# A change to a kernel

A Trainium2 kernel in Tile for eight cores. Each change is traced through the code before it is run; then its result is given, and at the end why.

## The inputs

From the reference program:

~~~python
D_MODEL = 2048
BATCH = 1
SEQ = 1024
DEPTH = 1
CHUNK = 64
EPS = 1e-6
D_A = D_MODEL // 2
A_HEADS = 8
A_DK = D_A // A_HEADS
A_DV = D_A // A_HEADS
D_B = D_MODEL // 2
CONV_W = 3
N_BRANCH = 2
IN_SIZES = (D_A, D_A, D_A, D_A, D_B, D_B, D_B, D_B)
IN_COLS = sum(IN_SIZES)
kernel_name = "hgrn2_shortconv_gated_hybrid"
_drawn_inputs = setup_float32
def setup_float32(seed: int = 0) -> dict:
    key = jax.random.key(0)
    ks = jax.random.split(key, 16)
    f32 = jnp.float32
    nrm = lambda k, shape, scale: (jax.random.normal(k, shape, f32) * scale)
    return {
        "x": nrm(ks[0], (BATCH, SEQ, D_MODEL), 1.0),
        "c": nrm(ks[1], (BATCH, D_MODEL), 1.0),
        "w_ada": nrm(ks[2], (DEPTH, D_MODEL, 3 * D_MODEL), D_MODEL ** -0.5),
        "b_ada": nrm(ks[3], (DEPTH, 3 * D_MODEL), 0.02),
        "g_pre": 1.0 + nrm(ks[4], (DEPTH, D_MODEL), 0.02),
        "w_in": nrm(ks[5], (DEPTH, D_MODEL, IN_COLS), D_MODEL ** -0.5),
        "lb_logits": nrm(ks[6], (DEPTH + 1, D_A), 0.1),
        "g_head_a": 1.0 + nrm(ks[7], (DEPTH, A_DV), 0.02),
        "conv_w": nrm(ks[8], (DEPTH, CONV_W, D_B), CONV_W ** -0.5),
        "conv_b": nrm(ks[9], (DEPTH, D_B), 0.02),
        "w_up_a": nrm(ks[10], (DEPTH, D_A, D_MODEL), D_A ** -0.5),
        "w_up_b": nrm(ks[11], (DEPTH, D_B, D_MODEL), D_B ** -0.5),
        "w_merge": nrm(ks[12], (DEPTH, D_MODEL, N_BRANCH * D_MODEL), D_MODEL ** -0.5),
        "b_merge": nrm(ks[13], (DEPTH, N_BRANCH * D_MODEL), 0.02),
        "w_o": nrm(ks[14], (DEPTH, D_MODEL, D_MODEL), D_MODEL ** -0.5),
        "g_post": 1.0 + nrm(ks[15], (DEPTH, D_MODEL), 0.02),
    }
def setup_float32(seed=0):
    import zlib
    import numpy as np
    out = dict(_drawn_inputs(seed))
    spreads = {}
    factors = {'g_pre': 3.018,
     'lb_logits': 3.998,
     'g_head_a': 64.0,
     'conv_b': 37.842,
     'b_merge': 8.0,
     'g_post': 14.766}
    for name, (base, spread) in spreads.items():
        noise = np.random.default_rng([zlib.crc32(name.encode()), seed]).standard_normal(out[name].shape)
        drawn = base * np.exp(spread * noise) if base else spread * noise
        out[name] = __import__('jax').numpy.asarray(drawn.astype(out[name].dtype))
    for name, factor in factors.items():
        out[name] = (out[name] * factor).astype(out[name].dtype)
    return out
def setup_inputs():
    return {k: jnp.asarray(v).astype(jnp.bfloat16) for k, v in setup_float32(0).items()}
~~~

## The kernel

This version passes the check below.

~~~python
from concourse import mybir
import concourse.bass as bass
from concourse.libnrt import ArmIdentity, get_fabric
from concourse.masks import make_identity
BF = mybir.dt.bfloat16
F32 = mybir.dt.float32
U16 = mybir.dt.uint16
A = mybir.AluOpType
AF = mybir.ActivationFunctionType
G = [list(range(8))]
EPS = 1e-6
D = 2048
KT = 16
def input_shard_spec():
    ax = ("core_a", "core_b", "hbm")
    return {
        "w_up_a": (None, None, ax),
        "w_up_b": (None, None, ax),
        "g_head_a": (None, None),
    }
def kernel(tc, ins, outs):
    nc = tc.nc
    out = outs[0]
    x = ins["x"][0]
    w_ada = ins["w_ada"][0]
    w_in = ins["w_in"][0]
    w_merge = ins["w_merge"][0]
    w_o = ins["w_o"][0]
    pid = nc.sync.partition_id()
    with tc.sbuf_pool(name="sb", bufs=1) as sb, tc.sbuf_pool(name="wk", bufs=1) as wk, \
            tc.psum_pool(name="ps", bufs=1) as pp:
        def slot(i, shape, name, dt=BF):
            return sb.tile(shape, dt, name=name, tag=f"t{i}")
        def big(name, shape=None, dt=F32):
            return pp.tile(shape or [128, 512], dt, name=name, tag="big", bufs=4)
        def tr(name, shape, dt):
            return pp.tile(shape, dt, name=name, tag="tr", bufs=2)
        def sc(name, shape, dt=F32):
            return pp.tile(shape, dt, name=name, tag="sc", bufs=1)
        def ob(name, shape, dt=F32):
            return pp.tile(shape, dt, name=name, tag="ob", bufs=1)
        nosync = mybir.DependencyInfo(mybir.DependencyClass.NoSync, mybir.DependencyReason.DATA)
        sync = mybir.DependencyInfo(mybir.DependencyClass.Sync, mybir.DependencyReason.DATA)
        last = {}
        def keep(key, one):
            if key in last:
                tc.add_manual_dep(one.ins, last[key].ins.name, nosync, reason="issue order")
            last[key] = one
            return one
        def ld(out, in_):
            return keep("ld", nc.sync.dma_start(out=out, in_=in_))
        def ln_exp_tables():
            tc.add_manual_dep(nc.scalar.preload_act_table_set("natural_log_exp_and_others").ins, last["act"].ins.name, nosync,
                              reason="table order")
        def act(*a, **k):
            return keep("act", nc.scalar.activation(*a, **k))
        last["act"] = nc.scalar.preload_act_table_set("natural_log_exp_and_others")
        vec = sb.tile([16, 128], BF, name="vec")
        vecb = sb.tile([16, 128], BF, name="vecb")
        vecc = sb.tile([4, 128], BF, name="vecc")
        xr = [slot(12, [128, D], "xr0"), slot(13, [128, D], "xr1"), slot(14, [128, 512], "xr2"), slot(18, [128, D], "xr3")]
        nc.scalar.dma_start(out=vec[:, :], in_=ins["c"][0].rearrange("(r p) -> r p", p=128))
        for i in range(2):
            ld(xr[i][:], x[128 * i:128 * i + 128, :])
        ld(vecb[:, :], ins["g_pre"][0].rearrange("(r p) -> r p", p=128))
        ada = [slot(j, [128, 4, 512], f"ada{j}") for j in range(3)]
        ada += [slot(3, [128, 2, 512], "ada3"), slot(7, [128, 2, 512], "ada4")]
        ada_v = w_ada.rearrange("(k p) e -> p k e", p=128)
        ld(ada[0][:], ada_v[:, 0:4, bass.ds(pid * 512, 512)])
        ld(vecc[:, :], ins["b_ada"][0][bass.ds(pid * 512, 512)].rearrange("(r p) -> r p", p=128))
        for t, k in ((ada[1], 4), (ada[2], 8), (ada[3], 12), (ada[4], 14)):
            ld(t[:], ada_v[:, k:k + t.shape[1], bass.ds(pid * 512, 512)])
        def ada_k(k):
            return ada[k // 4][:, k % 4, :] if k < 12 else ada[k // 2 - 3][:, k % 2, :]
        for g in range(4):
            ld(xr[2][32 * g:32 * g + 32, :], x[256:512, 512 * g:512 * g + 512][bass.ds(pid * 32, 32), :])
        wm = [slot(8 + j, [128, 4, 2, 256], f"wm{j}") for j in range(4)]
        wm_v = w_merge.rearrange("(k p) (b e) -> p k b e", p=128, b=2)
        def after(load, event):
            tc.add_manual_dep(load.ins, event.ins.name, sync, reason="the exchange takes the DMA engines first")
            return load
        def load_wm(j, b):
            return ld(wm[j][:, :, b, :], wm_v[:, 4 * j:4 * j + 4, b, bass.ds(pid * 256, 256)])
        for j in range(2):
            load_wm(j, 0)
        ident = sb.tile([128, 128], BF, name="ident")
        make_identity(nc, ident[:])
        ones = sb.tile([128, 128], BF, name="ones")
        nc.gpsimd.memset(ones[:], 1.0)
        onef = wk.tile([128, 128], F32, name="onef", tag="b")
        nc.gpsimd.memset(onef[:], 1.0)
        eps = sb.tile([128, 1], F32, name="eps")
        nc.vector.memset(eps[:], EPS)
        pm = sb.tile([128, 128], F32, name="pm")
        nc.gpsimd.memset(pm[:], 0.0)
        for s in (-96, -64, -32, 0, 32, 64, 96):
            nc.gpsimd.affine_select(out=pm[:], in_=pm[:], compare_op=A.not_equal, fill=1.0, base=s,
                                    pattern=[[-1, 128]], channel_multiplier=1)
        pmb = sb.tile([128, 128], BF, name="pmb")
        nc.gpsimd.tensor_copy(pmb[:], pm[:])
        def dv(one):
            return keep("dve", one)
        vps = sc("vps", [128, 16], BF)
        nc.tensor.transpose(vps[:], vec[:], ident[0:16, 0:16])
        Vc = sb.tile([128, 16], F32, name="Vc")
        dv(nc.vector.tensor_copy(Vc[:], vps[:]))
        ce = sb.tile([128, 16], F32, name="ce")
        act(ce[:], Vc[:], AF.Exp, scale=-1.0)
        cd = sb.tile([128, 16], F32, name="cd")
        dv(nc.vector.tensor_scalar(cd[:], ce[:], 1.0, None, A.add))
        cr = sb.tile([128, 16], F32, name="cr")
        dv(nc.vector.reciprocal(cr[:], cd[:]))
        cs = sb.tile([128, 16, 2], BF, name="cs")
        dv(nc.vector.tensor_tensor(cs[:, :, 0], cr[:], Vc[:], A.mult))
        c2 = sb.tile([128, 16], F32, name="c2")
        dv(nc.vector.tensor_tensor(c2[:], cr[:], Vc[:], A.mult))
        dv(nc.vector.tensor_tensor(cs[:, :, 1], c2[:], cs[:, :, 0], A.subtract))
        xT = [big(f"xT{j}", [128, 4, 256], BF) for j in range(4)]
        for i in range(2):
            for k in range(KT):
                nc.tensor.transpose(xT[k // 4][:, k % 4, 128 * i:128 * i + 128], xr[i][:, 128 * k:128 * k + 128], ident[:])
        vpb = tr("vpb", [128, 16], BF)
        nc.tensor.transpose(vpb[:], vecb[:], ident[0:16, 0:16])
        V = sb.tile([128, 16], F32, name="V")
        nc.scalar.copy(V[:], vpb[:])
        facs = sb.tile([128, 32], F32, name="facs")
        nc.gpsimd.memset(facs[:, 0:16], 1.0)
        nc.gpsimd.tensor_copy(facs[:, 16:32], V[:])
        offs = sb.tile([128, 8], F32, name="offs")
        nc.gpsimd.memset(offs[:, 0:4], 0.0)
        nc.gpsimd.memset(offs[:, 4:8], 1.0)
        fac = sb.tile([128, 4], F32, name="fac")
        pool_pid = nc.gpsimd.partition_id()
        nc.gpsimd.tensor_copy(fac[:], facs[:, bass.ds(pool_pid * 4, 4)])
        off = sb.tile([128, 1], F32, name="off")
        nc.gpsimd.tensor_copy(off[:], offs[:, bass.ds(pool_pid, 1)])
        mps = ob("mps", [128, 4])
        def mps_part(lo, hi):
            for k in range(lo, hi):
                for c in range(4):
                    for p in range(2):
                        one = nc.tensor.matmul(mps[:, c:c + 1], ada_k(k)[:, 128 * c:128 * c + 128], cs[:, k, p:p + 1],
                                               start=(k == 0 and c == 0 and p == 0), stop=False, skip_group_check=True)
                        if k == lo and c == 0 and p == 0 and lo:
                            pe(one)
                if k == 0:
                    for c in range(4):
                        nc.tensor.matmul(mps[:, c:c + 1], vecc[:], ident[0:4, c:c + 1], start=False, stop=False,
                                         skip_group_check=True)
            return one
        one = mps_part(0, 1)
        last["pe"] = one
        dg = wk.tile([128, 4, 128], F32, name="dg", tag="lf")
        rps = sc("rps", [128, 449])
        Rt = wk.tile([128, 448], F32, name="Rt", tag="th")
        xR = sb.tile([128, KT, 256], F32, name="xR", tag="ys1")
        ss = [sb.tile([128, 1], F32, name=f"xss{i}") for i in range(4)]
        COL = [0, 128, 256, 384]
        ROWS = [128, 128, 128, 64]
        junks = [slot((15, 16, 17, 16)[i], [128, 512 if i == 2 else D], f"junk{i}") for i in range(4)]
        def sq(i):
            rows = ROWS[i]
            junk = junks[i]
            if i != 1:
                act(junk[0:rows, :], xr[i][0:rows, :], AF.Square, accum_out=ss[i][0:rows, :])
            else:
                dv(nc.vector.scalar_tensor_tensor(junk[0:rows, :], xr[i][0:rows, :], 1.0, xr[i][0:rows, :],
                                                  A.mult, A.mult, accum_out=ss[i][0:rows, :]))
        def rstd(i):
            rstd_a(i)
            rstd_b(i)
        xrs = {}
        def rstd_a(i):
            rows = ROWS[i]
            ln = sb.tile([128, 1], F32, name=f"xln{i}")
            total = ss[i]
            if i == 2:
                total = rps[:, 448:449]
                pe(nc.tensor.matmul(total, pm[:], ss[2][:], start=True, stop=True, skip_group_check=True))
            act(ln[0:rows, :], total[0:rows, :], AF.Ln, scale=1.0 / D, bias=eps[0:rows, :])
            rs = sb.tile([128, 1], F32, name=f"xrs{i}")
            act(rs[0:rows, :], ln[0:rows, :], AF.Exp, scale=-0.5)
            xrs[i] = rs
        def rstd_b(i):
            rstd_dg(i)
            rstd_mm(i)
        dgb = [wk.tile([128, 2, 128], BF, name=f"dgb{i}") for i in range(2)]
        def rstd_dg(i):
            rows, rs = ROWS[i], xrs[i]
            eye = ident[0:rows, 0:rows]
            if i < 2:
                dv(nc.vector.tensor_scalar(dg[0:rows, i, 0:rows], eye, rs[0:rows, 0:1], None, A.mult))
            else:
                hi, lo = (dgb[i - 2][0:rows, j, 0:rows] for j in range(2))
                dv(nc.vector.tensor_scalar(hi, eye, rs[0:rows, 0:1], None, A.mult))
                dv(nc.vector.scalar_tensor_tensor(lo, eye, rs[0:rows, 0:1], hi, A.mult, A.subtract))
        def rstd_mm(i):
            rows = ROWS[i]
            o = rps[:, COL[i]:COL[i] + rows]
            if i < 2:
                pe(nc.tensor.matmul(o, onef[0:rows, :], dg[0:rows, i, 0:rows], start=True, stop=True, skip_group_check=True))
            else:
                for j in range(2):
                    pe(nc.tensor.matmul(o, ones[0:rows, :], dgb[i - 2][0:rows, j, 0:rows], start=(j == 0), stop=(j == 1),
                                        skip_group_check=True))
        def pe(one):
            return keep("pe", one)
        xTo = [tr("xToA", [128, 4, 128], BF), tr("xToB", [128, KT, 64], BF)]
        xRo = [sb.tile([128, KT, 32], F32, name="xRoA", tag="ys0"), slot(15, [128, KT, 64], "xRoB", F32)]
        def own_t(i):
            rows = ROWS[2 + i]
            for k in range(4 if i == 0 else KT):
                pe(nc.tensor.transpose(xTo[i][:, k, :], xr[2 + i][0:rows, 128 * k:128 * k + 128], ident[0:rows, 0:rows]))
        def own_r(i):
            lo, rows = COL[2 + i], ROWS[2 + i]
            dv(nc.vector.tensor_copy(Rt[:, lo:lo + rows], rps[:, lo:lo + rows]))
            if i == 0:
                dv(nc.vector.tensor_tensor(xRo[0][:].rearrange("p (g j) t -> p g j t", g=4),
                                           xTo[0][:].rearrange("p j (g t) -> p g j t", g=4),
                                           Rt[:, lo:lo + 128].rearrange("p (g t) -> p g t", g=4).unsqueeze(2)
                                           .to_broadcast([128, 4, 4, 32]), A.mult))
            else:
                dv(nc.vector.tensor_tensor(xRo[1][:], xTo[1][:],
                                           Rt[:, lo:lo + rows].unsqueeze(1).to_broadcast([128, KT, rows]), A.mult))
        sq(0)
        sq(1)
        rstd(0)
        rstd(1)
        dv(nc.vector.tensor_copy(Rt[:, 0:256], rps[:, 0:256]))
        def xr_part(j):
            dv(nc.vector.tensor_tensor(xR[:, 4 * j:4 * j + 4, :], xT[j][:],
                                       Rt[:, 0:256].unsqueeze(1).to_broadcast([128, 4, 256]), A.mult))
        xs = slot(16, [128, 4, 256], "xs")
        keep("act", nc.scalar.copy(xs[:], xT[3][:]))
        nc.gpsimd.tensor_tensor(xR[:, 12:16, :], xs[:], Rt[:, 0:256].unsqueeze(1).to_broadcast([128, 4, 256]), A.mult)
        for j in range(2):
            xr_part(j)
        one = mps_part(1, KT)
        pe(one)
        mymod = sb.tile([128, 4], F32, name="mymod")
        mod_made = dv(nc.vector.scalar_tensor_tensor(mymod[:], mps[:], off[:, 0:1], fac[:], A.add, A.mult))
        xr_part(2)
        mod = sb.tile([128, 8, 4], F32, name="mod")
        with tc.collective(replica_groups=G, shared_outs=[mod[:]], sems=2) as mc:
            recv, sent = mc.sems
            inc = mc.remote_dma_broadcast_einops(mod[:], mymod[:], remote_sem=recv, repeat="R p f -> S p R f", local_sem=sent)
            mc.wait_inc(recv, inc, acquire=[mod[:]])
        after(load_wm(2, 0), mod_made)
        load_wm(3, 0)
        for j in range(4):
            load_wm(j, 1)
        warm = big("warm")
        def fill(n, w=512):
            for _ in range(n):
                pe(nc.tensor.matmul(warm[:, 0:w], ident[:], ada[2][:, 3, 0:w], start=True, stop=True))
        own_t(0)
        sq(2)
        fill(1, 384)
        rstd_a(2)
        fill(2)
        fill(1, 128)
        modf = mod[:].rearrange("p r f -> p (r f)")
        gs = modf[:, 16:32]
        hT = [sb.tile([128, 8, KT, 32], BF, name=f"hT{q}", tag=f"H{q}") for q in range(4)]
        h0v = hT[0][:].rearrange("p a b c -> p (a b c)").rearrange("p (k t) -> p k t", t=256)
        first = {(b, c): big(f"mps{b}{c}") for b in range(2) for c in range(2)}
        def merge_mm(ps, h, qq, b, ks):
            for k in ks:
                for c in range(2):
                    one = nc.tensor.matmul(ps[b, c][:, 256 * qq:256 * qq + 256], wm[k // 4][:, k % 4, b, 128 * c:128 * c + 128],
                                           hk(2 * h + qq, k), start=(k == 0), stop=(k == KT - 1))
            return one
        def hk(q, k):
            return h0v[:, k, :] if q == 0 else hT[q][:, :, k, :]
        for k in range(KT):
            if k in (1, 5, 8, 10):
                nc.gpsimd.tensor_scalar(h0v[:, k, :], xR[:, k, :], gs[:, k:k + 1], modf[:, k:k + 1], A.mult, A.add)
            elif k in (3, 6, 9, 11, 13):
                act(h0v[:, k, :], xR[:, k, :], AF.Identity, scale=gs[:, k:k + 1], bias=modf[:, k:k + 1])
            else:
                dv(nc.vector.tensor_scalar(h0v[:, k, :], xR[:, k, :], gs[:, k:k + 1], modf[:, k:k + 1], A.mult, A.add))
            if k == 2:
                rstd_dg(2)
                last["pe"] = pe(merge_mm(first, 0, 0, 0, range(0, 3)))
                rstd_mm(2)
            if k == 7:
                own_r(0)
        hown = sb.tile([128, 3, KT, 32], BF, name="hown", tag="xres")
        ht = wk.tile([128, KT, 32], F32, name="ht", tag="bm")
        for eng, lo, hi in ((nc.gpsimd, 8, KT), (nc.vector, 0, 8)):
            ks = slice(lo, hi)
            ht1 = eng.tensor_tensor(ht[:, ks], xRo[0][:, ks], gs[:, ks].unsqueeze(2).to_broadcast([128, hi - lo, 32]), A.mult)
            h_made = eng.tensor_tensor(hown[:, 0, ks], ht[:, ks], modf[:, lo:hi].unsqueeze(2).to_broadcast([128, hi - lo, 32]),
                                       A.add)
            if eng is nc.vector:
                dv(ht1)
                dv(h_made)
        mc.wait_inc(sent, nc.gpsimd.remote_dma_broadcast_local_sem_inc, acquire_for_writing=[mymod[:]], block_collective=True)
        def own_rows():
            own_t(1)
            rstd_mm(3)
            own_r(1)
        def own_h():
            for k in range(KT):
                o, i = hown[:, 1:3, k, :], xRo[1][:, k, :].rearrange("p (q t) -> p q t", q=2)
                if k % 2:
                    act(o, i, AF.Identity, scale=gs[:, k:k + 1], bias=modf[:, k:k + 1])
                else:
                    dv(nc.vector.tensor_scalar(o, i, gs[:, k:k + 1], modf[:, k:k + 1], A.mult, A.add))
        def send_h(qs):
            with tc.collective(replica_groups=G, shared_outs=[hT[q][:] for q in qs], sems=1) as cc:
                (recv,) = cc.sems
                inc = 0
                for q in qs:
                    inc += cc.remote_dma_broadcast_einops(hT[q][:], hown[:, q - 1], remote_sem=recv,
                                                          repeat="R p k t -> S p R k t")
                cc.wait_inc(recv, inc, acquire=[hT[q][:] for q in qs])
        send_h((1,))
        cmask = sb.tile([128, 4, 128], BF, name="cmask")
        nc.gpsimd.memset(cmask[:], 1.0)
        nc.gpsimd.affine_select(out=cmask[:], in_=cmask[:], compare_op=A.is_ge, fill=0.0, base=0,
                                pattern=[[0, 4], [1, 128]], channel_multiplier=-1)
        nc.gpsimd.memset(cmask[0:64, :, 64:128], 0.0)
        smask = sb.tile([128, 512], BF, name="smask")
        nc.gpsimd.memset(smask[:], 1.0)
        nc.gpsimd.memset(smask[:].rearrange("p (c t) -> p c t", t=64)[:, :, 0:1], 0.0)
        at = sb.tile([128, 4, 128], BF, name="at")
        kz = sb.tile([128, 4, 2, 128], BF, name="kz")
        nc.gpsimd.memset(at[:], 0.0)
        nc.gpsimd.memset(kz[:], 0.0)
        u = sb.tile([128, 2 + 1024], BF, name="u")
        nc.gpsimd.memset(u[:, 0:2], 0.0)
        SEG = [1, 2, 5, 6, 0, 3, 4, 7]
        w_in_v = w_in.rearrange("(k p) e -> p k e", p=128)
        win = {}
        def load_win(n):
            s = SEG[n]
            win[s] = slot((n + 4) % 8, [128, KT, 128], f"win{s}")
            for j in range(2):
                ks = slice(8 * j, 8 * j + 8)
                ld(win[s][:, ks], w_in_v[:, ks, bass.ds(pid * 128 + s * 1024, 128)])
        for q in range(2):
            one = ld(xr[3][32 * q:32 * q + 32, :], x[256 * (q + 2):256 * (q + 3), :][bass.ds(pid * 32, 32), :])
            if q == 0:
                after(one, h_made)
        vec2 = sb.tile([11, 128], BF, name="vec2")
        ld(vec2[0:2, :], ins["lb_logits"][:, bass.ds(pid * 128, 128)])
        ld(vec2[2:3, :], ins["g_head_a"][:, :])
        ld(vec2[3:6, :], ins["conv_w"][0][:, bass.ds(pid * 128, 128)])
        ld(vec2[6:7, :], ins["conv_b"][:, bass.ds(pid * 128, 128)])
        bm_src = ins["b_merge"][0].rearrange("(b c) -> b c", b=2)
        for b in range(2):
            ld(vec2[7 + 2 * b:9 + 2 * b, :], bm_src[b][bass.ds(pid * 256, 256)].rearrange("(r p) -> r p", p=128))
        for n in range(8):
            load_win(n)
        wg = [slot(18 + j, [128, 8, 256], f"wg{j}") for j in range(2)]
        for j in range(2):
            ld(wg[j][:], ada_v[:, 8 * j:8 * j + 8, bass.ds(pid * 256 + 4096, 256)])
        wu = [slot(12, [128, 8, 256], "wua"), slot(13, [128, 8, 256], "wub")]
        for b, nm in enumerate(("w_up_a", "w_up_b")):
            ld(wu[b][:], ins[nm][0].rearrange("(k p) e -> p k e", p=128))
        bg = sb.tile([128, 256], BF, name="bg")
        ld(bg[:], ins["b_ada"][:, bass.ds(pid * 256 + 4096, 256)].to_broadcast([128, 256]))
        gpo = sb.tile([128, 256], BF, name="gpo")
        ld(gpo[:], ins["g_post"][:, bass.ds(pid * 256, 256)].to_broadcast([128, 256]))
        xres = sb.tile([128, 4, 512], BF, name="xres", tag="xres")
        xq = x.rearrange("(q r) c -> r q c", q=4)
        for g in range(4):
            ld(xres[32 * g:32 * g + 32, :, :], xq[bass.ds(pid * 32, 32), :, 512 * g:512 * g + 512])
        wo_slots = [14, 16, 17, 19, 15, 18, 4, 5, 6, 7, 0, 1, 2, 3, 8, 9]
        wo = []
        def load_wo(lo, hi):
            for k in range(lo, hi):
                t = slot(wo_slots[k], [128, D], f"wo{k}")
                ld(t[:], w_o[128 * k:128 * k + 128, :])
                wo.append(t)
        ys = [sb.tile([128, 8, 2, 512], BF, name=f"ys{h}", tag=f"ys{h}") for h in range(2)]
        Sst = [sb.tile([128, 128], F32, name=f"S{i}") for i in range(2)]
        def proj(h, s, name):
            ps = big(f"{name}{h}")
            for qq in range(2):
                for k in range(KT):
                    nc.tensor.matmul(ps[:, 256 * qq:256 * qq + 256], win[s][:, k, :], hk(2 * h + qq, k),
                                     start=(k == 0), stop=(k == KT - 1))
            return ps
        def w5(name, dt=F32, tag=None):
            return wk.tile([128, 512], dt, name=name, tag=tag or name)
        def c3(ap):
            return ap.rearrange("p (c t) -> p c t", t=64)
        def merge(h, hooks={}):
            ps = {(b, c): big(f"mps{b}{c}") for b in range(2) for c in range(2)} if h else first
            for qq in range(2):
                for b in range(2):
                    one = merge_mm(ps, h, qq, b, range(0 if h or qq or b else 3, KT))
                    if (qq, b) in hooks:
                        hooks[qq, b](one)
                    if qq == 1:
                        for c in range(2):
                            t = wk.tile([128, 512], BF, name=f"mg{h}{b}{c}")
                            yield t, ps[b, c], b, c
        mg = {}
        def merge_tanh(h, t, ps, b, c):
            act(t[:], ps[:], AF.Tanh, scale=0.5, bias=bmh[:, 2 * b + c:2 * b + c + 1])
            mg[h, b, c] = t
        def half(h, hook=None):
            fps = proj(h, 1, "f")
            th = w5("th")
            act(th[:], fps[:], AF.Tanh, scale=0.5)
            ln_exp_tables()
            ips = proj(h, 2, "i")
            if hook is not None:
                hook()
            lf = w5("lf")
            act(lf[:], th[:], AF.Ln, scale=h1[:, 0:1], bias=h2[:, 0:1])
            iT = w5("iT", BF)
            nc.scalar.copy(iT[:], ips[:])
            b = w5("b")
            nc.vector.tensor_tensor_scan(b[:], smask[:], lf[:], 0.0, A.mult, A.add)
            kk = w5("kk")
            nc.vector.tensor_scalar(kk[:], th[:], nh1[:, 0:1], h1[:, 0:1], A.mult, A.add)
            bm = w5("bm")
            nc.vector.tensor_tensor(c3(bm[:]), c3(b[:]), c3(b[:])[:, :, 31:32].to_broadcast([128, 8, 64]), A.subtract)
            bl = w5("bl")
            nc.vector.tensor_tensor(c3(bl[:]), c3(b[:])[:, :, 63:64].to_broadcast([128, 8, 64]), c3(b[:]), A.subtract)
            E4 = bl
            act(E4[:], bl[:], AF.Exp)
            E2 = w5("E2", tag="lf")
            act(E2[:], bm[:], AF.Exp, scale=-1.0)
            E1 = bm
            act(E1[:], bm[:], AF.Exp)
            E3 = b
            act(E3[:], b[:], AF.Exp)
            ko = w5("ko", BF)
            nc.vector.tensor_tensor(ko[:], kk[:], E4[:], A.mult)
            kr = w5("kr", BF)
            nc.vector.tensor_tensor(kr[:], kk[:], E2[:], A.mult)
            cps = proj(h, 5, "cc")
            cc_ = w5("cc_", tag="cv")
            nc.scalar.copy(cc_[:], cps[:])
            vt = tr("vt", [128, 4, 128], BF)
            for p in range(4):
                nc.tensor.transpose(vt[:, p, :], iT[:, 128 * p:128 * p + 128], ident[:])
            v = wk.tile([128, 4, 128], BF, name="v")
            nc.vector.tensor_copy(v[:], vt[:])
            vbp = proj(h, 6, "vb")
            o0 = 2 + 512 * h
            nc.vector.tensor_tensor(u[:, o0:o0 + 512], vbp[:], cc_[:], A.mult)
            kt_ = tr("kt_", [128, 4, 128], BF)
            for p in range(4):
                nc.tensor.transpose(kt_[:, p, :], ko[:, 128 * p:128 * p + 128], ident[:])
            nc.vector.tensor_copy(kz[0:64, :, 0, :], kt_[0:64])
            nc.vector.tensor_copy(kz[64:128, :, 1, :], kt_[64:128])
            cv = w5("cv")
            nc.scalar.activation(cv[:], u[:, o0:o0 + 512], AF.Identity, scale=cw[:, 2:3], bias=cw[:, 3:4])
            cv1 = cv
            nc.vector.scalar_tensor_tensor(cv1[:], u[:, o0 - 1:o0 + 511], cw[:, 1:2], cv[:], A.mult, A.add)
            cv2 = cv
            nc.vector.scalar_tensor_tensor(cv2[:], u[:, o0 - 2:o0 + 510], cw[:, 0:1], cv1[:], A.mult, A.add)
            qps = proj(h, 0, "q")
            qr = w5("qr", BF)
            nc.vector.tensor_tensor(qr[:], qps[:], E1[:], A.mult)
            qi = w5("qi", BF)
            nc.vector.tensor_tensor(qi[:], qps[:], E3[:], A.mult)
            Sb = wk.tile([128, 8, 128], BF, name="Sb")
            if h == 0:
                nc.vector.memset(Sst[0][:], 0.0)
            for g2 in range(2):
                ds = tr(f"ds{g2}", [128, 4, 128], F32)
                for c in range(4):
                    p = 2 * g2 + c // 2
                    nc.tensor.matmul(ds[:, c, :], kz[:, p, c % 2, :], v[:, p, :], start=True, stop=True)
                for c in range(4):
                    n = 4 * g2 + c
                    cur, nxt = Sst[n % 2], Sst[(n + 1) % 2]
                    if not (h == 0 and n == 0):
                        nc.scalar.copy(Sb[:, n, :], cur[:])
                    nc.vector.scalar_tensor_tensor(nxt[:], cur[:], E3[:, 64 * n + 63:64 * n + 64], ds[:, c, :], A.mult, A.add)
            zps = proj(h, 3, "z")
            tz = w5("tz")
            act(tz[:], zps[:], AF.Tanh, scale=0.5)
            zs = tz
            nc.vector.scalar_tensor_tensor(zs[:], tz[:], 1.0, zps[:], A.add, A.mult)
            scp = sc("scp", [128, 4, 128])
            for p in range(4):
                nc.tensor.matmul(scp[:, p, :], kr[:, 128 * p:128 * p + 128], qr[:, 128 * p:128 * p + 128], start=True, stop=True)
            nc.vector.copy_predicated(at[:], cmask[:].bitcast(U16), scp[:])
            bps = proj(h, 4, "bb")
            cb = cv2
            nc.vector.tensor_tensor(cb[:], bps[:], cv2[:], A.mult)
            op = ob("op", [128, 512])
            for p in range(4):
                first = h == 0 and p == 0
                nc.tensor.matmul(op[:, 128 * p:128 * p + 128], v[:, p, :], at[:, p, :], start=True, stop=False,
                                 skip_group_check=True)
                for e in range(2):
                    n = 2 * p + e
                    if first and e == 0:
                        continue
                    nc.tensor.matmul(op[:, 64 * n:64 * n + 64], Sb[:, n, :], qi[:, 64 * n:64 * n + 64], start=False,
                                     stop=True, skip_group_check=True)
            o2 = w5("o2", BF, tag="iT")
            nc.scalar.activation(o2[:], op[:], AF.Square)
            zbp = proj(h, 7, "zb")
            y = wk.tile([128, 2, 512], BF, name="y")
            tzb = w5("tzb")
            act(tzb[:], zbp[:], AF.Tanh, scale=0.5)
            ssp = sc("ssp", [128, 512])
            nc.tensor.matmul(ssp[:], ones[:], o2[:], start=True, stop=True)
            ln_exp_tables()
            ln = w5("rs")
            act(ln[:], ssp[:], AF.Ln, scale=1.0 / 128, bias=eps[:, 0:1])
            zbs = tzb
            nc.vector.scalar_tensor_tensor(zbs[:], tzb[:], 1.0, zbp[:], A.add, A.mult)
            rs = ln
            act(rs[:], ln[:], AF.Exp, scale=-0.5)
            nc.vector.tensor_tensor(y[:, 1, :], cb[:], zbs[:], A.mult)
            on = rs
            nc.vector.scalar_tensor_tensor(on[:], op[:], gh[:, 0:1], rs[:], A.mult, A.mult)
            nc.vector.tensor_tensor(y[:, 0, :], on[:], zs[:], A.mult)
            with tc.collective(replica_groups=G, shared_outs=[ys[h][:]], sems=1) as cc:
                (recv,) = cc.sems
                inc = cc.remote_dma_broadcast_einops(ys[h][:], y[:], remote_sem=recv, repeat="R p b t -> S p R b t")
                cc.wait_inc(recv, inc, acquire=[ys[h][:]])
        V2 = sb.tile([128, 11], F32, name="V2")
        bmh = sb.tile([128, 4], F32, name="bmh")
        def channel_vectors(mm):
            last["pe"] = mm
            vps2 = ob("vps2", [128, 11], BF)
            pe(nc.tensor.transpose(vps2[:], vec2[:], ident[0:11, 0:11]))
            rstd_dg(3)
            dv(nc.vector.tensor_copy(V2[:], vps2[:]))
            dv(nc.vector.tensor_scalar(bmh[:], V2[:, 7:11], 0.5, None, A.mult))
            own_rows()
        for i, one in enumerate(merge(0, {(0, 1): lambda mm: (sq(3), rstd_a(3)), (1, 0): channel_vectors})):
            merge_tanh(0, *one)
            if i == 1:
                own_h()
                send_h((2, 3))
        lbd = sb.tile([128, 1], F32, name="lbd")
        dv(nc.vector.tensor_tensor(lbd[:], V2[:, 0:1], V2[:, 1:2], A.subtract))
        lbt = sb.tile([128, 1], F32, name="lbt")
        act(lbt[:], lbd[:], AF.Tanh, scale=0.5)
        h1 = sb.tile([128, 1], F32, name="h1")
        dv(nc.vector.tensor_scalar(h1[:], lbt[:], -0.25, 0.25, A.mult, A.add))
        nh1 = sb.tile([128, 1], F32, name="nh1")
        dv(nc.vector.tensor_scalar(nh1[:], lbt[:], 0.25, -0.25, A.mult, A.add))
        h2 = sb.tile([128, 1], F32, name="h2")
        dv(nc.vector.tensor_scalar(h2[:], lbt[:], 0.25, 0.75, A.mult, A.add))
        gh = sb.tile([128, 1], F32, name="gh")
        dv(nc.vector.tensor_scalar(gh[:], V2[:, 2:3], 0.5, None, A.mult))
        cw = sb.tile([128, 4], F32, name="cw")
        dv(nc.vector.tensor_scalar(cw[:], V2[:, 3:7], 0.5, None, A.mult))
        half(0)
        csb = wk.tile([128, KT, 32], BF, name="csb", tag="qr")
        nc.vector.tensor_copy(csb[:], cs[:, :, 0:1].to_broadcast([128, KT, 32]))
        gps = big("gps", [128, 256])
        for k in range(KT):
            g = k % 4
            nc.tensor.matmul(gps[32 * g:32 * g + 32, :], csb[:, k, :], wg[k // 8][:, k % 8, :], start=(k < 4), stop=(k >= 12),
                             tile_position=(0, 32 * g))
        ghi = wk.tile([128, 256], BF, name="ghi", tag="kk")
        nc.scalar.copy(ghi[:], gps[:])
        glo = wk.tile([128, 256], BF, name="glo", tag="qi")
        nc.vector.tensor_tensor(glo[:], gps[:], ghi[:], A.subtract)
        gp = sb.tile([128, 512], BF, name="gp")
        def gate2():
            gpt = big("gpt", [128, 256])
            nc.tensor.matmul(gpt[:], pmb[:], ghi[:], start=True, stop=False)
            nc.tensor.matmul(gpt[:], pmb[:], glo[:], start=False, stop=True)
            ga = wk.tile([128, 256], F32, name="ga", tag="tz")
            nc.vector.tensor_tensor(ga[:], gpt[:], bg[:], A.add)
            gb = wk.tile([128, 256], BF, name="gb", tag="tzb")
            nc.vector.scalar_tensor_tensor(gb[:], ga[:], 0.5, gpo[:], A.mult, A.mult)
            gall = slot(18, [128, 8, 256], "gall")
            with tc.collective(replica_groups=G, shared_outs=[gall[:]], sems=1) as cc:
                (recv,) = cc.sems
                inc = cc.remote_dma_broadcast_einops(gall[:], gb[:], remote_sem=recv, repeat="R p f -> S p R f")
                cc.wait_inc(recv, inc, acquire=[gall[:]])
            gallf = gall[:].rearrange("p r f -> p (r f)")
            for g in range(4):
                nc.vector.tensor_copy(gp[32 * g:32 * g + 32, :], gallf[32 * g:32 * g + 32, 512 * g:512 * g + 512])
        load_wo(0, 5)
        half(1, gate2)
        load_wo(5, 14)
        for one in merge(1):
            merge_tanh(1, *one)
        load_wo(14, 16)
        rr = [sb.tile([128, 8, 2, 32], BF, name=f"rr{q}") for q in range(4)]
        for h in range(2):
            for qq in range(2):
                q = 2 * h + qq
                mt = wk.tile([128, 8, 2, 32], BF, name="mt", tag=("qr", "qi", "y", "Sb")[q])
                for c in range(2):
                    part = []
                    for b in range(2):
                        ps = big("ups", [128, 256])
                        for k in range(8):
                            nc.tensor.matmul(ps[:], wu[b][:, k, 128 * c:128 * c + 128], ys[h][:, k, b, 256 * qq:256 * qq + 256],
                                             start=(k == 0), stop=(k == 7))
                        t = wk.tile([128, 256], F32, name=f"pp{b}", tag=("kk", "bl")[b])
                        nc.vector.scalar_tensor_tensor(t[:], mg[h, b, c][:, 256 * qq:256 * qq + 256], 1.0, ps[:], A.add, A.mult)
                        part.append(t)
                    nc.vector.tensor_tensor(mt[:, :, c, :], part[0][:].rearrange("p (s t) -> p s t", t=32),
                                            part[1][:].rearrange("p (s t) -> p s t", t=32), A.add)
                with tc.collective(replica_groups=G, shared_outs=[rr[q][:]], sems=1) as cc:
                    (recv,) = cc.sems
                    inc = cc.remote_dma_broadcast_einops(rr[q][:], mt[:], remote_sem=recv, rearrange="R p S c t -> S p R c t")
                    cc.wait_inc(recv, inc, acquire=[rr[q][:]])
        ln_exp_tables()
        place = {ArmIdentity(k, n=128).logical: ArmIdentity(k, n=128).pa for k in range(128)}
        fabric = get_fabric()
        def twin(i):
            return pieces[i][3] < 512 and pieces[i][2] == 0
        def to_first():
            for arm in tc.SwitchCoreId([mybir.EngineType.Pool, mybir.EngineType.SP], n=128):
                rank = arm.logical % 8
                first = place[arm.logical - rank]
                def mask(pa_):
                    return fabric.get_dma_mask(pa_.rid, int(pa_.se_id), first.rid, int(first.se_id))
                def engines(pa_):
                    return bin(mask(pa_)).count("1")
                if rank == 0:
                    cc.wait_entry_barrier(synchronizes=[])
                for i, (rv, q, lo, n) in enumerate(pieces):
                    if rank != 0:
                        cc.remote_dma(rv[:, rank, :], rv[:, 0, :], remote_sem=cc.sems[i], pid=first.pnc,
                                      routing_id=first.rid, dma_engine_mask=mask(arm.pa),
                                      local_sem=cc.sems[6] if twin(i) else None)
                    else:
                        cc.wait_inc(cc.sems[i], sum(engines(place[arm.logical + r]) for r in range(1, 8)),
                                    acquire=[rv[:, 1:8, :]])
                        for g in range(4):
                            cols = slice(512 * g + lo, 512 * g + lo + n)
                            nc.sync.dma_start(out=out[0, 256 * q:256 * q + 256, cols].rearrange("(r t) c -> t r c", t=32),
                                              in_=rv[32 * g:32 * g + 32, :, :])
                if rank != 0:
                    firsts = [p[0][:, 0, :] for i, p in enumerate(pieces) if twin(i)]
                    cc.wait_inc(cc.sems[6], len(firsts) * engines(arm.pa), acquire_for_writing=firsts, block_collective=True)
        def wproj(q, ps, lo, hi, c0, n):
            for k in range(lo, hi):
                for g in range(4):
                    one = nc.tensor.matmul(ps[32 * g:32 * g + 32, :], rr[q][:, k // 2, k % 2, :],
                                           wo[k][:, 512 * g + c0:512 * g + c0 + n],
                                           start=(k == 0), stop=(k == KT - 1), tile_position=(0, 32 * g))
                    if k == lo and g == 0:
                        keep("w", one)
            last["w"] = one
            return one
        def fv(one):
            return keep("fin", one)
        def gather(q, pg, ps, c0):
            n = ps.shape[-1]
            jk = wk.tile([128, n], BF, name="jk", tag="iT")
            ss = wk.tile([128, 1], F32, name="oss", tag=f"oss{c0}")
            act(jk[:], ps[:], AF.Square, accum_out=ss[:])
            sums = [(pm, ss)]
            if q < 3:
                hi = wk.tile([128, 1], BF, name="osh")
                fv(nc.vector.tensor_copy(hi[:], ss[:]))
                lo = wk.tile([128, 1], BF, name="osl")
                fv(nc.vector.tensor_tensor(lo[:], ss[:], hi[:], A.subtract))
                sums = [(pmb, hi), (pmb, lo)]
            fv(nc.vector.tensor_tensor(pg[:, c0:c0 + n], ps[:], gp[:, c0:c0 + n], A.mult))
            return sums
        def total(parts):
            tot = sc("tot", [128, 1])
            for i, (ones_, ss) in enumerate(parts):
                keep("w", nc.tensor.matmul(tot[:], ones_[:], ss[:], start=(i == 0), stop=(i == len(parts) - 1)))
            return tot
        def finish(q, pg, tot):
            ln = wk.tile([128, 1], F32, name="oln")
            act(ln[:], tot[:], AF.Ln, scale=0.25 / D, bias=eps[:, 0:1])
            rs = wk.tile([128, 1], F32, name="ors")
            act(rs[:], ln[:], AF.Exp, scale=-0.5)
            for rv, of, lo, n in pieces:
                if of == q:
                    fv(nc.vector.scalar_tensor_tensor(rv[:, 0, :], pg[:, lo:lo + n], rs[:, 0:1], xres[:, q, lo:lo + n],
                                                      A.mult, A.add))
        rvs = [sb.tile([128, 8, 512 if i < 2 else 256], BF, name=f"rv{i}", tag=("H0", "H1", "H2", "H3", "ys0", "ys1")[i])
               for i in range(6)]
        pieces = [(rvs[0], 0, 0, 512), (rvs[1], 1, 0, 512)]
        pieces += [(rvs[2 + i], 2 + i // 2, 256 * (i % 2), 256) for i in range(4)]
        with tc.collective(replica_groups=G, shared_outs=[rv[:] for rv in rvs], sems=7) as cc:
            held = None
            for q in range(4):
                pg = w5("pg", tag=("th", "lf")[q % 2])
                parts = []
                for c0, n in ((0, 512),) if q < 3 else ((0, 384), (384, 128)):
                    cut = 6 if q < 3 else 8
                    ps = big("wps", [128, n])
                    if held is not None and c0 == 0:
                        wproj(q, ps, 0, cut, c0, n)
                        tot = total(held[2])
                        wproj(q, ps, cut, KT, c0, n)
                        finish(*held[:2], tot)
                    else:
                        wproj(q, ps, 0, KT, c0, n)
                    parts += gather(q, pg, ps, c0)
                held = (q, pg, parts)
            finish(*held[:2], total(parts))
            to_first()
~~~

## The check

Each version is built for the chip and then run in the instruction-level simulator with its race detector on. The run must end, and the outputs must be finite and agree with the reference within bounds. A version can fail by a data race, a semaphore race, a deadlock, NaN or inf, wrong values, a read of memory that it has not written, or a refusal by the build. The simulator fills memory that was never written with NaN and refuses most reads of bytes that still belong to an earlier tile. Tile gives a tile its slot at its first write; tiles of one tag take their slots in the order in which the code first writes them, while other ready work may be reordered; a deadlock over slots is found when the kernel is built.

## Change 1, to the kernel above

~~~diff
--- before.py
+++ after.py
@@ -383,6 +383,9 @@
                     nc.tensor.matmul(ps[:, 256 * qq:256 * qq + 256], win[s][:, k, :], hk(2 * h + qq, k),
                                      start=(k == 0), stop=(k == KT - 1))
             return ps
+        def tokens(h, p, k):
+            q, j = 2 * h + p // 2, p % 2
+            return h0v[:, k, 128 * j:128 * j + 128] if q == 0 else hT[q][:, 4 * j:4 * j + 4, k, :]
         def w5(name, dt=F32, tag=None):
             return wk.tile([128, 512], dt, name=name, tag=tag or name)
         def c3(ap):
@@ -407,13 +410,17 @@
             th = w5("th")
             act(th[:], fps[:], AF.Tanh, scale=0.5)
             ln_exp_tables()
-            ips = proj(h, 2, "i")
+            ips = big(f"i{h}")
+            for p in range(4):
+                for k in range(KT):
+                    nc.tensor.matmul(ips[:, 128 * p:128 * p + 128], tokens(h, p, k), win[2][:, k, :],
+                                     start=(k == 0), stop=(k == KT - 1))
             if hook is not None:
                 hook()
             lf = w5("lf")
             act(lf[:], th[:], AF.Ln, scale=h1[:, 0:1], bias=h2[:, 0:1])
-            iT = w5("iT", BF)
-            nc.scalar.copy(iT[:], ips[:])
+            v = wk.tile([128, 4, 128], BF, name="v")
+            nc.scalar.copy(v[:].rearrange("p a b -> p (a b)"), ips[:])
             b = w5("b")
             nc.vector.tensor_tensor_scan(b[:], smask[:], lf[:], 0.0, A.mult, A.add)
             kk = w5("kk")
@@ -437,11 +444,6 @@
             cps = proj(h, 5, "cc")
             cc_ = w5("cc_", tag="cv")
             nc.scalar.copy(cc_[:], cps[:])
-            vt = tr("vt", [128, 4, 128], BF)
-            for p in range(4):
-                nc.tensor.transpose(vt[:, p, :], iT[:, 128 * p:128 * p + 128], ident[:])
-            v = wk.tile([128, 4, 128], BF, name="v")
-            nc.vector.tensor_copy(v[:], vt[:])
             vbp = proj(h, 6, "vb")
             o0 = 2 + 512 * h
             nc.vector.tensor_tensor(u[:, o0:o0 + 512], vbp[:], cc_[:], A.mult)
~~~

### Trace

1. The hunks, in order.
 - Hunk 1 adds `tokens(h, p, k)`, an access pattern of 128 token columns for quarter `2 * h + p // 2`, taken from `h0v` or `hT[q]`. It allocates nothing.
 - Hunk 2 replaces `proj(h, 2, "i")` by 64 matmuls into `ips = big(f"i{h}")` (tag `big`, one bank). The tokens are now the stationary operand and `win[2]` the moving one. `iT` goes, `v` (wk, tag `v`, 1024 bytes per partition) is made here, and ScalarE fills it from `ips`.
 - Hunk 3 removes `vt` (tag `tr`), its four transposes, the later creation of `v`, and the VectorE copy into it.

2. Which tokens does `tokens` select?
 - h=0, p=0: q=0, j=0, giving `h0v[:, k, 0:128]`. p=1: q=0, j=1, columns 128:256.
 - h=0, p=2: q=1, j=0, giving `hT[1][:, 0:4, k, :]`, shape [128, 4, 32]. p=3: blocks 4:8.
 - h=1, p=0: q=2, blocks 0:4. Last, p=3: q=3, blocks 4:8.

 The old product read `hk(q, k)`, which is `h0v[:, k, :]` or `hT[q][:, :, k, :]`, so its token index was 32 * block + t. Blocks 0:4 are tokens 0 to 127 and blocks 4:8 are 128 to 255. The old `iT[:, 128 * p:128 * p + 128]` covered half-tokens 128p to 128p+127, which fall in quarter `2h + p // 2` at offset `128 * (p % 2)`. The two selections coincide for all eight (h, p).

3. Does the product have the right orientation? The Trainium skill's page "TensorE: Matmul & The Clock Gate" states that a matmul computes `lhsT.T @ rhs`. Here `lhsT` is [128 features, 128 tokens] and `rhs` is `win[2][:, k, :]`, [128 features, 128 channels]. The output is [128 tokens, 128 channels], summed over 16 values of k. The old `vt[:, p, :]` was the transpose of [channels, tokens], so also [tokens, channels]. The old route rounded once to bf16 in `iT` and moved that bf16 through the transpose. The new copy rounds fp32 to bf16 once. Values agree.

4. Is the new stationary operand legal? For q of 1 to 3 its free pattern is [512, 4], [1, 32] elements, because one block of `hT` is 16 * 32 = 512 elements. All of it stays inside a row of 8 * 512 = 4096. Partitions come from dim 0 alone with 128 rows, and later dims are element steps along the partition.
 - The Trainium skill's SBUF page describes operands as a start address with step/count pairs in a 4-D layout, and records TensorE stationary reads with a later step. 512 fits the 16-bit step.
 - The free size is 128, the array width.
 - Fast weight load carries a limit on the column step, -1023 to 1024. The steps 1 and 512 lie inside it, but the Trainium skill does not say how that mode treats a two-level pattern. The kernel's other stationary operands have one contiguous free run, so this form is new. The code gives no line that forbids it; a small residue of doubt remains.

5. PSUM accumulation. `ips` is one 2 KiB bank, [128, 512] fp32. The loops give p=0, k=0 `start=True`; k=1 to 14 neither; k=15 `stop=True`; then p=1 starts. Each `start` clears written-bits over the whole bank on all four quadrants. Could that damage group p=0? Its sixteen matmuls are complete in program order before p=1 begins, the data stays, and nothing adds to columns 0:128 afterwards. No two groups are open together. At p=3 columns 384:512 are finished likewise, so all 512 columns are written before the copy.

6. Is each read preceded by its write? `hT` and `h0v` come through the same tiles as in `proj(h, 1, "f")`, which reads both quarters of the half just before. For h=1 the writes arrive through `send_h((2, 3))`, whose `wait_inc(..., acquire=[...])` names the tiles. `win[2]` is loaded by `load_win(1)` into slot 5 and read under that name. Slot 5 is next written by `wo7`, loaded by `load_wo(5, 14)` after `half(1)`, with the dependency on these matmuls tracked from the tile.

7. `v`: writer and readers. `nc.scalar.copy(v[:].rearrange("p a b -> p (a b)"), ips[:])` writes 512 bf16 per partition; the sizes are 4 * 128 = 512 on both sides. ScalarE may read fp32 PSUM and write bf16 SBUF. Readers are `ds` (`v[:, p, :]`) and `op`, both later under the same name. `iT` has no remaining reader in `half`.

8. Can the earlier birth of `v` deadlock? Tag `v` has one slot. In half 1 the copy must wait until half 0's last `op` matmul releases it.
 - Those matmuls need half 0's `at`, `Sb`, `qi` and `v`, all produced by code before half 1.
 - While waiting, half 1's `ips` holds one of four `big` banks, but half 0's `q`, `z`, `bb`, `zb` banks precede it in tag order, as do `gps` and half 1's `f`. None of them requires a half 1 result.
 - `gate2` in half 1 takes `gpt` after `ips`; it needs `ghi` and `glo`, made earlier.

 The waits all point backwards.

9. Removed waits and tags. The removed VectorE copy ordered `vt` before `v`; the ScalarE copy now depends on the `ips` matmuls directly. Tag `tr` (2 slots) now runs `kt_`, `ds0`, `ds1` per half, each with its own reader: the `kz` copies for `kt_`, the state updates for `ds`. Tag `iT` still serves `o2` (1024 bytes) and `jk` (at most 1024 bytes), so its size is unchanged. PSUM stays at 4 + 2 + 1 + 1 = 8 banks.

10. Name capture. `half` binds `b` as a tile and `first` as a flag, while `tokens` uses only its arguments, `h0v` and `hT`. The loop variables `p` and `k` in `half` are local and reassigned before later use. `win[2]` is keyed by segment, not by load order, and `SEG[1]` is 2. No shadowing reaches the new code.

11. Weighing. No fault was met: token order, orientation, accumulation, slot order and lifetimes all hold. The riskiest new access is `hT[q][:, 4 * j:4 * j + 4, k, :]` as a stationary operand; its contents are closed by `else hT[q][:, :, k, :]` in `hk`, which fixes the same block-then-token order. The forecast is that the version should pass, with a build refusal of the two-level stationary pattern as the main remaining risk.

Verdict before the run: it passes the check (chance of passing: 88 in 100).

### Result

The version was refused by the build.

~~~text
AssertionError: matmul: the stationary operand (lhsT) lowers to [[4096, 128], [512, 4], [1, 32]], which must be a [K, M] pattern with exactly one free dimension (got 3 dims including the partition dim); slice or rearrange lhsT so its free dims merge (the compiler back end: "RHS AP can only have one free dimension")
~~~

## Trying a fix

The message refuses a stationary operand with pattern [[4096, 128], [512, 4], [1, 32]]. 4096 = 8 * 16 * 32 elements is a row of `hT[q]`, 128 its partitions, 512 = 16 * 32 one block, and [4], [32] the blocks and tokens of `hT[q][:, 4 * j:4 * j + 4, k, :]`. The two free steps cannot merge, since 512 is not 32. Hunk 1 of the change builds this slice and hunk 2 passes it as `lhsT`; before, `hT[q]` was read in matmuls only as a moving operand, all eight blocks at once. In program order it first occurs at h=0, p=2, where q becomes 1. Step 4 noted the doubt without finding the rule. The repair must give each matmul one free dimension: one block of 32 tokens, its output at partitions 32 * g. Four column tiles, as in `wproj`, need neither a staging tile nor a new exchange layout.

~~~diff
--- before.py
+++ after.py
@@ -384,7 +384,7 @@
                                      start=(k == 0), stop=(k == KT - 1))
             return ps
-        def tokens(h, p, k):
-            q, j = 2 * h + p // 2, p % 2
-            return h0v[:, k, 128 * j:128 * j + 128] if q == 0 else hT[q][:, 4 * j:4 * j + 4, k, :]
+        def tokens(h, p, k, g):
+            q, r = 2 * h + p // 2, 4 * (p % 2) + g
+            return h0v[:, k, 32 * r:32 * r + 32] if q == 0 else hT[q][:, r, k, :]
         def w5(name, dt=F32, tag=None):
             return wk.tile([128, 512], dt, name=name, tag=tag or name)
@@ -414,6 +414,7 @@
             for p in range(4):
                 for k in range(KT):
-                    nc.tensor.matmul(ips[:, 128 * p:128 * p + 128], tokens(h, p, k), win[2][:, k, :],
-                                     start=(k == 0), stop=(k == KT - 1))
+                    for g in range(4):
+                        nc.tensor.matmul(ips[32 * g:32 * g + 32, 128 * p:128 * p + 128], tokens(h, p, k, g), win[2][:, k, :],
+                                         start=(k == 0), stop=(k == KT - 1), tile_position=(0, 32 * g))
             if hook is not None:
                 hook()
~~~

Every stationary slice is now [128, 32] with a single step of 1, for `h0v` and `hT` alike. Block r = 4 * (p % 2) + g lands at partitions 32 * g, so `v` keeps its token order. The matmuls rise from 64 to 256 per half. Four accumulation groups are open together, but in different quadrants, and each p ends before the next starts, so no start clears an open group. No space is added. The earlier write of `v` remains the smaller risk. Chance of passing: 90 in 100.

The patched version passed the check.

The run confirms that one free dimension per stationary slice satisfies the build, and that values, groups and the earlier `v` pass; no hunk was run alone, and the patched version was not run on a chip. The patch cures the fault and adds no ordering. It gives up the 128-token stationary operand for four of 32 and 256 matmuls per half. A token-contiguous copy of `hT[q]` is another place to mend.

## Why change 1 failed

The deciding rule is in the build's own assertion: outside the DoubleRow modes, a matmul's stationary operand is a [K, M] pattern with one free dimension, so its free dims must merge. Before the change `proj` kept `win[s][:, k, :]` stationary and passed `hT[q][:, :, k, :]`, all eight blocks rather than four, through `hk` as the moving operand, which the build accepted with two free dimensions.

On a chip. The build refuses this version, so no program exists and nothing reaches a chip.

The trace in hindsight. Step 4 went wrong. It derived the pattern correctly, noticed that "the kernel's other stationary operands have one contiguous free run, so this form is new", and then rested on "The code gives no line that forbids it". The 4-D layout it cited is the general operand encoding, and the recorded stationary read with a later step does not show that this build accepts two free dimensions.

The printed code could show that the slice does not merge, and that the stationary slices of the starting kernel (for example `win[s][:, k, :]`, `csb[:, k, :]`, `rr[q][:, k // 2, k % 2, :]`) have one free dimension. The refusal itself was only hinted at by that contrast.

Step 11 did name this refusal as the main remaining risk, but ranked it below a pass. The trace named no other fault, and the patched version met none: steps 2, 3 and 8, on token order, orientation and the slot of `v`, hold.

To carry over. When a change swaps a matmul's operands, outside the DoubleRow modes, lower the new `lhsT` slice to its steps and counts and check that its free dimensions merge into one. A slice accepted as the moving operand may be refused as the stationary one.
